# A change to a kernel

A Trainium2 kernel in Tile. Each change is traced through the code before it is run; then its result is given, and at the end why.

## The inputs

From the reference program:

~~~python
D_MODEL = 2048
BATCH = 1
SEQ = 256
DEPTH = 1
CHUNK = 64
N_META = 16
Q_BLOCK = 128
EPS = 1e-6
D_SSM = D_MODEL // 2
SSM_GROUP = 16
N_SSM_GROUPS = D_SSM // SSM_GROUP
SSM_STATE = 64
DT_MIN = 1e-3
DT_MAX = 1e-1
MLA_HEADS = 8
QK_NOPE = 128
QK_ROPE = 64
V_HEAD = 128
Q_LORA = 512
KV_LORA = 256
D_ATTN = MLA_HEADS * V_HEAD
ROPE_BASE = 10000.0
D_MIX = D_SSM + D_ATTN
D_IN = D_SSM + Q_LORA + KV_LORA + QK_ROPE
D_FF = 5504
CONV_W = 3
kernel_name = "hybrid_s5_mla_convffn_block"
_first_inputs = setup_inputs
_narrow_inputs = setup_inputs
~~~

The reference program's inputs, by name, type and shape:

~~~text
x: float32 [1, 256, 2048]
meta_tokens: float32 [16, 2048]
mix_norm: float32 [1, 2048]
w_in: float32 [1, 2048, 1856]
lam_re: float32 [1, 64, 64]
lam_im: float32 [1, 64, 64]
log_dt: float32 [1, 64]
b_re: float32 [1, 64, 64, 16]
b_im: float32 [1, 64, 64, 16]
c_re: float32 [1, 64, 16, 64]
c_im: float32 [1, 64, 16, 64]
d_skip: float32 [1, 1024]
w_glu: float32 [1, 1024, 1024]
b_glu: float32 [1, 1024]
q_a_norm: float32 [1, 512]
w_q_b: float32 [1, 512, 1536]
kv_a_norm: float32 [1, 256]
w_kv_b: float32 [1, 256, 2048]
out_norm_ssm: float32 [1, 1024]
out_norm_attn: float32 [1, 1024]
w_out: float32 [1, 2048, 2048]
ffn_norm: float32 [1, 2048]
w_up: float32 [1, 2048, 11008]
conv_w: float32 [1, 3, 5504]
conv_b: float32 [1, 5504]
w_down: float32 [1, 5504, 2048]
final_norm: float32 [2048]
~~~

## The kernel

This version passes the check below.

~~~python
import math
import numpy as np
import concourse.bass as bass
import concourse.tile as tile
from concourse import mybir
from concourse.masks import make_identity
F32 = mybir.dt.float32
F32R = mybir.dt.float32r
BF16 = mybir.dt.bfloat16
I32 = mybir.dt.int32
AF = mybir.ActivationFunctionType
ALU = mybir.AluOpType
AX = mybir.AxisListType
PSUM = bass.MemoryType.PSUM
P = 128
RAW_BUFS = 4
SPLIT_BUFS = 3
D = 2048
KT = D // P
SEQ = 256
META = 16
L = SEQ + META
T0 = META - 2
TG = L - T0
DS = 1024
ST = DS // P
QL = 512
KVL = 256
H = 8
NOPE = 128
ROPE = 64
VH = 128
FF = 5504
FT = FF // P
EPS = 1e-6
SCALE = 1.0 / math.sqrt(NOPE + ROPE)
NEG = -1.0e30
G = 64
C = 16
NQ = G // 2
Q = 4
NJ = L // Q
NT = G // 4
J0 = T0 // Q
NS = NJ - J0
TS = Q * NS
VEC = {}
_o = 0
for _n, _w in (("mix", 16), ("ffn", 16), ("fin", 16), ("qa", 4), ("kva", 2), ("ossm", 8),
               ("oattn", 8), ("bglu", 8), ("cw0", FT), ("cw1", FT), ("cw2", FT), ("cb", FT)):
    VEC[_n] = _o
    _o += _w
NV = _o
TWO_PI_A = 6.28125
TWO_PI_B = float((np.array([2 * math.pi - TWO_PI_A], np.float32).view(np.uint32) & np.uint32(0xFFFFF000)).view(np.float32)[0])
TWO_PI_C = float(np.float32(2 * math.pi - TWO_PI_A - TWO_PI_B))
MAGIC = 12582912.0
LN2_A = 0.693359375
LN2_B = math.log(2.0) - LN2_A
CB = 8
class Stream:
    def __init__(self, nc, pool, src):
        self.nc, self.pool, self.src = nc, pool, src
        self.total = src.shape[0]
        self.loaded, self.split, self.left, self.n = [], [], [], 0
        self.done, self.plain = 0, 29
    def load(self):
        n = self.n
        self.n += 1
        raw = self.pool.tile([P, CB, P], F32, name=f"raw{n}", tag="raw", bufs=RAW_BUFS)
        for i in range(2 if n == 0 else 1):
            part = slice(4 * i, 4 * i + 4) if n == 0 else slice(0, CB)
            dma = self.nc.sync.dma_start(out=raw[:, part].rearrange("p a b -> p (a b)"),
                                         in_=self.src[n][:, part.start * P:part.stop * P])
            self.last = dma.ins
        self.loaded.append(raw)
    def ahead(self, n):
        nc = self.nc
        while len(self.split) < n:
            if not self.loaded:
                if self.n == self.total:
                    return
                self.load()
            raw = self.loaded.pop(0)
            if len(self.split) + self.done < self.plain:
                self.split.append((raw, raw))
                continue
            wh = self.pool.tile([P, CB, P], F32R, name="wh", tag="wh", bufs=SPLIT_BUFS)
            wl = self.pool.tile([P, CB, P], F32R, name="wl", tag="wl", bufs=SPLIT_BUFS)
            nc.scalar.copy(out=wh, in_=raw)
            self.last_lo = nc.vector.tensor_tensor(out=wl, in0=raw, in1=wh.bitcast(F32), op=ALU.subtract).ins
            self.split.append((wh, wl))
    def chunk(self):
        self.ahead(1)
        self.done += 1
        return self.split.pop(0)
    def blocks(self, n):
        k = 0
        while k < n:
            if not self.left:
                wh, wl = self.chunk()
                self.left = [(wh[:, i], wl[:, i]) for i in range(CB)]
                self.ahead(self.look)
            m = min(len(self.left), n - k)
            part, self.left = self.left[:m], self.left[m:]
            yield k, part
            k += m
            self.tick((0.44 if self.done <= self.plain else 0.33) * m)
    def gemm_plain(self, ps, xs, start=True, stop=True):
        n = len(xs)
        for k, part in self.blocks(n):
            for i, (w, _) in enumerate(part):
                self.nc.tensor.matmul(ps, lhsT=w, rhs=xs[k + i], start=start and k + i == 0,
                                      stop=stop and k + i == n - 1)
    def gemm(self, ps, xs, start=True, stop=True):
        pe, n = self.nc.tensor, len(xs)
        for k, part in self.blocks(n):
            for i, (wh, wl) in enumerate(part):
                xh, xl = xs[k + i]
                pe.matmul(ps, lhsT=wh, rhs=xh, start=start and k + i == 0, stop=False)
                pe.matmul(ps, lhsT=wh, rhs=xl, start=False, stop=False)
            for i, (wh, wl) in enumerate(part):
                pe.matmul(ps, lhsT=wl, rhs=xs[k + i][0], start=False, stop=stop and k + i == n - 1)
    def gemm_half(self, ps, xs):
        for k, part in self.blocks(CB):
            for i, (w, _) in enumerate(part):
                for e in range(2):
                    self.nc.tensor.matmul(ps[64 * e:64 * e + 64], lhsT=w[:, 64 * e:64 * e + 64], rhs=xs[2 * (k + i) + e],
                                          start=k + i == 0, stop=k + i == CB - 1)
    def gemm_wide(self, ps, xs):
        pe, n = self.nc.tensor, len(xs)
        def heads(k, part):
            for i, (wh, wl) in enumerate(part):
                pe.matmul(ps, lhsT=wh, rhs=xs[k + i], start=k + i == 0, stop=k + i == n - 1)
        def tails(k, part):
            for i, (wh, wl) in enumerate(part):
                pe.matmul(ps[:, 0], lhsT=wl, rhs=xs[k + i][:, 0], start=False, stop=False)
        for k, part in self.blocks(n):
            for f in (heads, tails) if k == 0 else (tails, heads):
                f(k, part)
def body(tc, nc, A, out, dbg=None):
    from contextlib import ExitStack, nullcontext
    v, s, pe, gp = nc.vector, nc.scalar, nc.tensor, nc.gpsimd
    def dump(name, ap):
        if dbg and name in dbg:
            nc.sync.dma_start(out=dbg[name], in_=ap)
    with ExitStack() as top:
        const = top.enter_context(tc.tile_pool(name="const", bufs=1))
        wpool = top.enter_context(tc.tile_pool(name="wpool", bufs=1))
        pmm = top.enter_context(tc.tile_pool(name="pmm", bufs=1, space=PSUM))
        W = Stream(nc, wpool, A["w_stream"])
        def ps_mm(name):
            return pmm.tile([P, 512], F32, name=name, tag="mm", bufs=2)
        def ps_ax(name, tag="sc"):
            return pmm.tile([P, 512], F32, name=name, tag=tag, bufs=2)
        vec = const.tile([P, NV], F32, name="vec")
        hT = const.tile([P, KT, L], F32, name="hT")
        prm = const.tile([P, 3, NQ], F32, name="prm")
        BC = const.tile([P, 2, 2, NQ, C], F32, name="BC", tag="BC")
        Bp, Cp = BC[:, 0], BC[:, 1]
        dsk = const.tile([P, NT // 2, 2, C], F32, name="dsk")
        rot = const.tile([P, 2, L], F32, name="rot")
        def load(dst, src):
            nc.sync.dma_start(out=dst, in_=src)
        def load_h(k0, k1):
            load(hT[:, k0:k1, :], A["hT"][:, k0:k1, :])
        W.load()
        nc.scalar.dma_start(out=vec[:, 0:KT], in_=A["vecs"][:, 0:KT])
        load_h(0, 2)
        load_h(2, 4)
        W.load()
        load_h(4, 8)
        W.load()
        load(prm, A["ssm_lam"])
        W.load()
        load_h(8, 12)
        W.load()
        load_h(12, 16)
        W.load()
        def col(name, k):
            o = VEC[name] + k
            return vec[:, o:o + 1]
        ones = const.tile([P, P], F32, name="ones")
        v.memset(ones, 1.0)
        wm = ps_ax("warm")
        for _ in range(11):
            pe.matmul(wm[:, 0:P], lhsT=ones, rhs=ones, start=True, stop=True)
        ident = const.tile([P, P], F32, name="ident")
        make_identity(nc, ident)
        mq = const.tile([1, P], BF16, name="mq")
        gp.memset(mq, 0.0)
        gp.memset(mq[:, 0:64], 1.0)
        mneg = const.tile([1, 64], BF16, name="mneg")
        gp.memset(mneg, NEG)
        chains = []
        def tick(us):
            for c in list(chains):
                c[1] -= us
                while c[1] <= 0 and c in chains:
                    more = next(c[0], None)
                    if more is None:
                        chains.remove(c)
                    else:
                        c[1] += more
        def start(chain, us=0.0):
            chains.append([chain, us])
        def drain():
            while chains:
                tick(1.0)
        W.tick, W.look = tick, 0
        def rstd_cols(acc, n, width, nt, name, by_root=False):
            nb = width // nt
            ps = ps_ax(f"ps_{name}")
            for b in range(nb):
                pe.matmul(ps[0:nt, b:b + 1], lhsT=acc[:, b * nt:(b + 1) * nt], rhs=ones[:, 0:1],
                          start=True, stop=True)
            def tiny(i, dt=F32):
                return const.tile([P, 4], dt, name=f"{i}_{name}", tag=f"rs_{i}", bufs=2)[0:nt, 0:nb]
            m, y, z, y0 = tiny("m"), tiny("y"), tiny("z"), tiny("y0", I32)
            v.tensor_scalar(out=m, in0=ps[0:nt, 0:nb], scalar1=1.0 / n, scalar2=EPS, op0=ALU.mult, op1=ALU.add)
            if by_root:
                s.activation(out=z, in_=m, func=AF.Sqrt)
                v.reciprocal(out=y, in_=z)
                src = y
            else:
                v.tensor_scalar(out=y0, in0=m.bitcast(I32), scalar1=-0.5, scalar2=1597463007.0,
                                op0=ALU.mult, op1=ALU.add)
                src = y0.bitcast(F32)
            for _ in range(1 if by_root else 3):
                v.tensor_tensor(out=z, in0=src, in1=m, op=ALU.mult)
                v.scalar_tensor_tensor(out=z, in0=z, scalar=-0.5, in1=src, op0=ALU.mult, op1=ALU.mult)
                v.scalar_tensor_tensor(out=y, in0=z, scalar=1.5, in1=src, op0=ALU.add, op1=ALU.mult)
                src = y
            return y
        def rstd(acc, n, width, nt, name, got, wait=5.0, urgent=False):
            r = const.tile([P, L], F32, name=f"r_{name}", tag="rs_r", bufs=2)[:, :width]
            got.append(r)
            with tc.high_priority() if urgent else nullcontext():
                y = rstd_cols(acc, n, width, nt, name)
            yield wait
            with tc.high_priority() if urgent else nullcontext():
                ps = ps_ax(f"pb_{name}")
                for b in range(width // nt):
                    pe.matmul(ps[:, b * nt:(b + 1) * nt], lhsT=y[:, b:b + 1].to_broadcast([nt, P]),
                              rhs=ident[0:nt, 0:nt], start=True, stop=True)
                s.copy(out=r, in_=ps[:, :width])
        def preload(func, after):
            d = const.tile([1, 1], F32, name="tbl", tag="tbl")
            s.activation(out=d, in_=after, func=func)
        def square_add(acc, x, width, first, eng=v):
            sq = const.tile([P, L], F32, name="sq", tag="sq", bufs=2)[:, :width]
            s.activation(out=acc if first else sq, in_=x, func=AF.Square)
            if not first:
                eng.tensor_tensor(out=acc, in0=acc, in1=sq, op=ALU.add)
        MUL, ADD, SUB = ALU.mult, ALU.add, ALU.subtract
        def tt(o, a, b, op):
            v.tensor_tensor(out=o, in0=a, in1=b, op=op)
        mix = top.enter_context(ExitStack())
        s5x = ExitStack()
        s5 = s5x.enter_context(tc.tile_pool(name="s5", bufs=1))
        att = mix.enter_context(tc.tile_pool(name="att", bufs=1, side="right"))
        hgx = ExitStack()
        hgp = hgx.enter_context(tc.tile_pool(name="hg", bufs=1, side="right"))
        hg = hgp.tile([P, KT, L], F32, name="hg")
        u = s5.tile([P, ST, Q, NJ], F32, name="u", tag="u_nat")
        u4 = s5.tile([P, NT, 2, NJ], F32, name="u4", tag="u4")
        acc = const.tile([P, L], F32, name="ss_h", tag="ss", bufs=2)
        first = [ps_mm("pz0"), ps_mm("pz1"), ps_ax("pz2", "pt"), ps_ax("pz3", "pt")]
        for kq in range(4):
            ks = range(4 * kq, 4 * kq + 4)
            for k in ks:
                s.activation(out=hg[:, k], in_=hT[:, k], func=AF.Copy, scale=col("mix", k))
            for m in range(4):
                W.gemm_plain(first[m][:, :L], [hg[:, k] for k in ks], start=kq == 0, stop=kq == 3)
                square_add(acc, hT[:, 4 * kq + m], L, kq + m == 0, gp)
            if kq == 1:
                for t_, src in ((Bp, "ssm_b"), (Cp, "ssm_c")):
                    with tc.issue_after(W.last):
                        load(t_, A[src])
        got = []
        start(rstd(acc, D, L, 68, "h", got, 10.0, True), 4.0)
        def z_tile(m, ps):
            c0 = T0 if 8 <= m < 12 else 0
            (W.gemm_plain if m < 14 else W.gemm_half)(ps[:, :L - c0], [hg[:, k, c0:] for k in range(KT)])
            return ps
        first.append(z_tile(4, ps_ax("pz4", "py")))
        first.append(z_tile(5, ps_ax("pz5", "py")))
        load(vec[:, KT:], A["vecs"][:, KT:])
        load(dsk, A["ssm_d"])
        load(rot, A["rot"])
        drain()
        r0 = got[0]
        def small(name):
            return s5.tile([P, NQ], F32, name=name)
        def exp_exact(o, x, tag):
            xc, k, r, p = small(f"xc{tag}"), small(f"k{tag}"), small(f"rr{tag}"), small(f"pp{tag}")
            v.tensor_scalar(out=xc, in0=x, scalar1=-87.0, scalar2=89.0, op0=ALU.max, op1=ALU.min)
            v.tensor_scalar(out=k, in0=xc, scalar1=1.0 / math.log(2.0), scalar2=MAGIC, op0=MUL, op1=ADD)
            v.tensor_scalar(out=k, in0=k, scalar1=MAGIC, scalar2=None, op0=SUB)
            v.scalar_tensor_tensor(out=r, in0=k, scalar=-LN2_A, in1=xc, op0=MUL, op1=ADD)
            v.scalar_tensor_tensor(out=r, in0=k, scalar=-LN2_B, in1=r, op0=MUL, op1=ADD)
            v.tensor_scalar(out=p, in0=r, scalar1=1.0 / 5040.0, scalar2=None, op0=MUL)
            for f in (720.0, 120.0, 24.0, 6.0, 2.0, 1.0):
                v.scalar_tensor_tensor(out=p, in0=p, scalar=1.0 / f, in1=r, op0=ADD, op1=MUL)
            v.tensor_scalar(out=p, in0=p, scalar1=1.0, scalar2=None, op0=ADD)
            ki = s5.tile([P, NQ], I32, name=f"ki{tag}")
            v.tensor_scalar(out=ki, in0=k, scalar1=127.0, scalar2=8388608.0, op0=ADD, op1=MUL)
            tt(o, p, ki.bitcast(F32), MUL)
        lre, lim, ldt = prm[:, 0, :], prm[:, 1, :], prm[:, 2, :]
        dt_ = small("dt_")
        exp_exact(dt_, ldt, "d")
        mag, ar, ai = small("mag"), small("ar"), small("ai")
        tt(ar, lre, dt_, MUL)
        tt(ai, lim, dt_, MUL)
        n_, sn, cs = small("n_"), small("sn"), small("cs")
        v.tensor_scalar(out=n_, in0=ai, scalar1=1.0 / (2 * math.pi), scalar2=MAGIC, op0=MUL, op1=ADD)
        v.tensor_scalar(out=n_, in0=n_, scalar1=MAGIC, scalar2=None, op0=SUB)
        for c_ in (TWO_PI_A, TWO_PI_B, TWO_PI_C):
            v.scalar_tensor_tensor(out=ai, in0=n_, scalar=-c_, in1=ai, op0=MUL, op1=ADD)
        v.tensor_scalar(out=ai, in0=ai, scalar1=-3.1415925, scalar2=3.1415925, op0=ALU.max, op1=ALU.min)
        s.activation(out=sn, in_=ai, func=AF.Sin)
        s.activation(out=cs, in_=ai, func=AF.Sin, scale=0.5)
        preload(AF.Exp, cs[0:1, 0:1])
        exp_exact(mag, ar, "m")
        tt(cs, cs, cs, MUL)
        v.tensor_scalar(out=cs, in0=cs, scalar1=-2.0, scalar2=1.0, op0=MUL, op1=ADD)
        pw = s5.tile([P, 2, NQ, 5], F32, name="pw")
        gp.memset(pw[:, 0, :, 0:1], 1.0)
        gp.memset(pw[:, 1, :, 0:1], 0.0)
        a1r, a1i = small("a1r"), small("a1i")
        tt(a1r, mag, cs, MUL)
        tt(a1i, mag, sn, MUL)
        x1, x2 = small("x1"), small("x2")
        v.tensor_copy(out=pw[:, 0, :, 1], in_=a1r)
        v.tensor_copy(out=pw[:, 1, :, 1], in_=a1i)
        for k in (2, 3, 4):
            tt(x1, pw[:, 0, :, k - 1], a1r, MUL)
            tt(x2, pw[:, 1, :, k - 1], a1i, MUL)
            tt(pw[:, 0, :, k], x1, x2, SUB)
            tt(x1, pw[:, 0, :, k - 1], a1i, MUL)
            tt(x2, pw[:, 1, :, k - 1], a1r, MUL)
            tt(pw[:, 1, :, k], x1, x2, ADD)
        A4, A8, A16 = (s5.tile([P, 2, 2, NQ], F32, name=n) for n in ("A4", "A8", "A16"))
        gp.tensor_copy(out=A4[:, 0, 0], in_=pw[:, 0, :, 4])
        gp.tensor_copy(out=A4[:, 1, 0], in_=pw[:, 1, :, 4])
        pr_, pi_ = pw[:, 0, :, 4], pw[:, 1, :, 4]
        for a_ in (A8, A16):
            tt(x1, pr_, pr_, MUL)
            tt(x2, pi_, pi_, MUL)
            tt(a_[:, 0, 0], x1, x2, SUB)
            tt(x1, pr_, pi_, MUL)
            v.tensor_scalar(out=a_[:, 1, 0], in0=x1, scalar1=2.0, scalar2=None, op0=MUL)
            pr_, pi_ = a_[:, 0, 0], a_[:, 1, 0]
        for a_ in (A4, A8, A16):
            gp.tensor_copy(out=a_[:, 0, 1], in_=a_[:, 0, 0])
            gp.tensor_scalar(out=a_[:, 1, 1], in0=a_[:, 1, 0], scalar1=-1.0, scalar2=None, op0=MUL)
        den, cr, ci = small("den"), small("cr"), small("ci")
        tt(x1, lre, lre, MUL)
        tt(x2, lim, lim, MUL)
        tt(den, x1, x2, ADD)
        v.reciprocal(out=den, in_=den)
        nr = small("nr")
        v.tensor_scalar(out=nr, in0=a1r, scalar1=1.0, scalar2=None, op0=SUB)
        tt(x1, nr, lre, MUL)
        tt(x2, a1i, lim, MUL)
        tt(x1, x1, x2, ADD)
        tt(cr, x1, den, MUL)
        tt(x1, a1i, lre, MUL)
        tt(x2, nr, lim, MUL)
        tt(x1, x1, x2, SUB)
        tt(ci, x1, den, MUL)
        Bb = s5.tile([P, 2, NQ, C], F32, name="Bb")
        t1 = s5.tile([P, NQ, C], F32, name="t1", tag="U")
        crb = cr.unsqueeze(2).to_broadcast([P, NQ, C])
        cib = ci.unsqueeze(2).to_broadcast([P, NQ, C])
        tt(Bb[:, 0], Bp[:, 0], crb, MUL)
        tt(t1, Bp[:, 1], cib, MUL)
        tt(Bb[:, 0], Bb[:, 0], t1, SUB)
        tt(Bb[:, 1], Bp[:, 1], crb, MUL)
        tt(t1, Bp[:, 0], cib, MUL)
        tt(Bb[:, 1], Bb[:, 1], t1, ADD)
        v.tensor_scalar(out=Cp[:, 1], in0=Cp[:, 1], scalar1=-1.0, scalar2=None, op0=MUL)
        X = s5.tile([P, 2064], F32, name="X", tag="xl")[:, 0:2048].rearrange("p (b t r s i c) -> p b t r s i c",
                                                                          b=2, t=4, r=2, s=2, i=Q)
        lin = hgp.tile([P, 8, 2, 2, P], F32, name="lin")
        R = s5.tile([P, 2, NJ // 2, 2, 8], F32, name="R", tag="R")
        S = s5.tile([P, NJ, 2, NQ], F32, name="S", tag="S")
        Y = s5.tile([P, NQ, 2, Q, C], F32, name="Y", tag="Y")
        def products(a, bb, qs, n):
            ar_, ai_ = (x.unsqueeze(3).to_broadcast([P, 8, n, C]) for x in a)
            br_, bi_ = (bb[:, c_, qs].unsqueeze(2).to_broadcast([P, 8, n, C]) for c_ in range(2))
            T = s5.tile([P, 4, 8, n, C], F32, name="U", tag="U")
            T = [T[:, i] for i in range(4)]
            tt(T[0], br_, ar_, MUL)
            tt(T[1], bi_, ai_, MUL)
            tt(T[2], br_, ai_, MUL)
            tt(T[3], bi_, ar_, MUL)
            return T
        def ssm_y(b):
            qs = slice(8 * b, 8 * b + 8)
            T = products([pw[:, c_, qs, 0:Q] for c_ in range(2)], Cp, qs, Q)
            tt(Y[:, qs, 0], T[0], T[1], ADD)
            tt(Y[:, qs, 1], T[3], T[2], SUB)
        def ssm_spread():
            for x in range(8):
                t_lo, s2, g2 = x // 4, x // 2 % 2, x % 2
                for i in range(Q):
                    r = 64 * s2 + C * i
                    (nc.sync, nc.scalar)[i % 2].dma_start(out=u4[r:r + C, t_lo::2, g2, :], in_=u[C * x:C * x + C, :, i, :])
        def ssm_x(b):
            qs, X_ = slice(8 * b, 8 * b + 8), X[:, b % 2]
            T = products([pw[:, c_, qs, 4:0:-1] for c_ in range(2)], Bb, qs, 4)
            T = [t_.rearrange("p (t s) i c -> p t s (i c)", s=2) for t_ in T]
            Xv = X_.rearrange("p t r s i c -> p t r s (i c)")
            tt(Xv[:, :, 0], T[0], T[1], SUB)
            tt(Xv[:, :, 1], T[2], T[3], ADD)
            for e in range(2):
                pt = ps_ax(f"ptx{b}{e}", "pt")
                for t in range(2):
                    for c_ in range(2):
                        o_ = P * (2 * t + c_)
                        pe.transpose(pt[:, o_:o_ + P], X_[:, 2 * e + t, c_].rearrange("p s i c -> p (s i c)"), ident)
                s.copy(out=lin[:, 2 * b + e].rearrange("p t r n -> p (t r n)"), in_=pt)
        def ssm_in(b):
            ps = [ps_ax(f"psin{b}_{s2}", "py") for s2 in range(2)]
            for t in range(2):
                for c_ in range(2):
                    o_ = NJ * (2 * t + c_)
                    for s2 in range(2):
                        for g2 in range(2):
                            k_, n_ = slice(64 * s2, 64 * s2 + 64), slice(64 * g2, 64 * g2 + 64)
                            pe.matmul(ps[s2][n_, o_:o_ + NJ], lhsT=lin[k_, b, t, c_, n_], rhs=u4[k_, 2 * b + t, g2, :],
                                      start=True, stop=True)
            for s2 in range(2):
                s.copy(out=S[:, :, :, 4 * b + s2:4 * b + 4:2].rearrange("p j r t -> p t r j"),
                       in_=ps[s2][:, :4 * NJ].rearrange("p (t r j) -> p t r j", t=2, r=2))
        def ssm_pairs(b):
            qs = slice(4 * b, 4 * b + 8)
            for step, a_ in ((2, A4), (4, A8)):
                n = NJ // step
                to = S[:, step - 1::step, :, qs]
                for r in range(2):
                    tt(R[:, r, :n], S[:, step // 2 - 1::step, :, qs],
                       a_[:, r, :, qs].unsqueeze(1).to_broadcast([P, n, 2, 8]), MUL)
                tt(to, to, R[:, 0, :n], ADD)
                tt(to, to, R[:, 1, :n, ::-1], ADD)
        def ssm_scan():
            for j in range(7, NJ - 1, 4):
                pr_ = s5.tile([P, 2, 2, NQ], F32, name="pr_", tag="pr_", bufs=2)
                tt(pr_, S[:, j - 4].unsqueeze(1).to_broadcast([P, 2, 2, NQ]), A16, MUL)
                tt(S[:, j], S[:, j], pr_[:, 0], ADD)
                tt(S[:, j], S[:, j], pr_[:, 1, ::-1], ADD)
                yield 1.0
            F = s5.tile([P, 2, 8, 2, NQ], F32, name="F", tag="U")
            for lo, step, a_ in ((5, 4, A8), (2, 2, A4)):
                js = range(lo, NJ - 1, step)
                for j in js[::8]:
                    n = min(8, len(range(j, NJ - 1, step)))
                    hi = j + (n - 1) * step + 1
                    E, h_ = S[:, j:hi:step], step // 2
                    for r in range(2):
                        tt(F[:, r, :n], S[:, j - h_:hi - h_:step], a_[:, r].unsqueeze(1).to_broadcast([P, n, 2, NQ]), MUL)
                    tt(E, E, F[:, 0, :n], ADD)
                    tt(E, E, F[:, 1, :n, ::-1], ADD)
                    yield 3.0
        def rotate(dst, src, c0, w_):
            sw = att.tile([P, L], F32, name="sw", tag="sw", bufs=2)[:, :w_]
            for blk in range(4):
                a_, b_ = 32 * blk, 32 * (blk ^ 1)
                s.copy(out=sw[b_:b_ + 32], in_=src[a_:a_ + 32])
            tt(sw, sw, rot[:, 1, c0:c0 + w_], MUL)
            tt(dst, src, rot[:, 0, c0:c0 + w_], MUL)
            tt(dst, dst, sw, ADD)
        def norm_split(acc, src, n, width, feat, gname, hi, lo, tag, pace=0.0):
            got = []
            yield from rstd(acc, feat, width, {L: 68, TG: 86, TS: 65}[width], tag, got)
            r_ = got[0]
            for k in range(n):
                with tc.issue_after(W.last_lo) if pace else nullcontext():
                    v.scalar_tensor_tensor(out=src[:, k], in0=src[:, k], scalar=col(gname, k), in1=r_,
                                           op0=MUL, op1=MUL)
                if hi is not None:
                    s.copy(out=hi[:, k], in_=src[:, k])
                    tt(lo[:, k], src[:, k], hi[:, k].bitcast(F32), SUB)
                if pace:
                    yield pace
        def new_acc(tag, width):
            return const.tile([P, L], F32, name=f"ss_{tag}", tag="ss", bufs=2)[:, :width]
        def kernel_products(t):
            if t == 0:
                pk.extend(ps_ax(f"pk{g2}", "pt") for g2 in range(2))
            for s2 in range(2):
                q, r = 2 * t + s2, 32 * (2 * (t % 2) + s2)
                for c_ in range(2):
                    for g2 in range(2):
                        k_ = slice(64 * g2, 64 * g2 + 64)
                        pe.matmul(pk[g2][r:r + 32, 64 * (t // 2):64 * (t // 2) + 64],
                                  lhsT=Bb[k_, c_, 2 * t:2 * t + 2, :].rearrange("p s c -> p (s c)"),
                                  rhs=Y[k_, q, c_].rearrange("p k c -> p (k c)"), start=c_ == 0, stop=c_ == 1,
                                  tile_position=(64 * g2, r))
        def kernel_blocks():
            ks = s5.tile([P, NT // 2, 2, Q * C], F32, name="ks", tag="R")
            for g2 in range(2):
                src = pk[g2].rearrange("p (t k) -> p t k", k=Q * C)
                tt(ks[:, :, g2, 0:C], src[:, :, 0:C], dsk[:, :, g2], ADD)
                s.copy(out=ks[:, :, g2, C:], in_=src[:, :, C:])
            li.append(s5.tile([P, NT // 2, 2, P], F32, name="li0", tag="xl"))
            li.append(const.tile([P, NT // 2, 2, P], F32, name="li1", tag="BC"))
            for t_lo in range(2):
                gp.memset(li[t_lo], 0.0)
                for s2 in range(2):
                    r = 32 * (2 * t_lo + s2) + C * s2
                    for i in range(Q):
                        w_ = C * (Q - i)
                        o_ = 64 * s2 + C * i
                        load(li[t_lo][o_:o_ + C, :, :, o_:o_ + w_].rearrange("p t g n -> p (t g) n"),
                             ks[r:r + C, :, :, 0:w_].rearrange("p t g n -> p (t g) n"))
        pk, li = [], []
        W.look = SPLIT_BUFS - 1
        qa = att.tile([P, 4, TG], F32, name="qa", tag="qa")
        kva = att.tile([P, 2, L], F32, name="kva", tag="kva")
        kr = att.tile([P, L], F32, name="kr")
        qahl = att.tile([P, 2, 4, TG], F32R, name="qahl", tag="ybh")
        for m in range(15):
            c0 = T0 if 8 <= m < 12 else 0
            w_ = L - c0
            ps = first[m] if m < len(first) else z_tile(m, ps_mm(f"pz{m}"))
            dst = u[:, m] if m < 8 else qa[:, m - 8] if m < 12 else kva[:, m - 12] if m < 14 else kr
            if m < 8:
                tt(dst, ps[:, :L].rearrange("p (j i) -> p i j", i=Q), r0.rearrange("p (j i) -> p i j", i=Q), MUL)
            else:
                tt(dst, ps[:, :w_], r0[:, c0:], MUL)
            if m == 14:
                sw = att.tile([P, L], F32, name="sw", tag="sw", bufs=2)
                for e in range(2):
                    s.copy(out=sw[64 * e:64 * e + 64], in_=kr[64 - 64 * e:128 - 64 * e])
                tt(kr, kr, sw, ADD)
            if 8 <= m < 14:
                lo_ = 8 if m < 12 else 12
                if m == lo_:
                    acc = new_acc(f"z{m}", w_)
                square_add(acc, dst, w_, m == lo_)
            if m == 11:
                start(norm_split(acc, qa, 4, TG, QL, "qa", qahl[:, 0], qahl[:, 1], "qa"), 4.0)
            if m == 13:
                kvhl = att.tile([P, 2, 2, L], F32R, name="kvhl", tag="qa")
                kvh, kvl = kvhl[:, 0], kvhl[:, 1]
                start(norm_split(acc, kva, 2, L, KVL, "kva", kvh, kvl, "kva"), 4.0)
            if m == 5:
                ssm_x(0)
                ssm_x(1)
            if m == 6:
                ssm_x(2)
                ssm_x(3)
            if m in (7, 8):
                ssm_y(2 * (m - 7))
                ssm_y(2 * (m - 7) + 1)
            if m == 7:
                ssm_spread()
            for b in {9: (0, 1, 2), 10: (3, 4, 5), 11: (6, 7)}.get(m, ()):
                ssm_in(b)
                if b % 2:
                    ssm_pairs(b - 1)
            if m == 11:
                start(ssm_scan(), 0.0)
            if m >= 12:
                for t in range(6 * (m - 12), min(6 * (m - 12) + 6, NT)):
                    kernel_products(t)
        kernel_blocks()
        hgx.close()
        late = mix.enter_context(tc.tile_pool(name="late", bufs=1, side="right", reuse_waits="tile"))
        y4 = s5.tile([P, NT, 2, NJ], F32, name="y4", tag="u_nat")
        def ssm_out(b):
            py = [ps_ax(f"pyo{b}_{g2}", "pt") for g2 in range(2)]
            for g2 in range(2):
                for n in range(4):
                    t = 4 * b + n
                    pe.matmul(py[g2][:, n * NJ:(n + 1) * NJ], lhsT=li[t % 2][:, t // 2, g2, :], rhs=u4[:, t, g2, :],
                              start=n == 0, stop=False, skip_group_check=True)
            for n in range(4):
                for c_ in range(2):
                    for s2 in range(2):
                        q = 2 * (4 * b + n) + s2
                        for g2 in range(2):
                            k_ = slice(64 * g2, 64 * g2 + 64)
                            pe.matmul(py[g2][64 * s2:64 * s2 + 64, n * NJ + 1:(n + 1) * NJ],
                                      lhsT=Y[k_, q, c_].rearrange("p k c -> p (k c)"), rhs=S[k_, 0:NJ - 1, c_, q],
                                      start=False, stop=n == 3 and c_ == 1, skip_group_check=True)
            for g2 in range(2):
                s.activation(out=y4[:, 4 * b:4 * b + 4, g2, :],
                             in_=py[g2][:, :4 * NJ].rearrange("p (t j) -> p t j", t=4), func=AF.Gelu_apprx_tanh)
        def gather():
            for x in range(8):
                t_lo, s2, g2 = x // 4, x // 2 % 2, x % 2
                for i in range(Q):
                    r = 64 * s2 + C * i
                    (nc.sync, nc.scalar)[i % 2].dma_start(out=g[C * x:C * x + C, :, i, :], in_=y4[r:r + C, t_lo::2, g2, J0:])
        def gelu_split():
            for k in range(ST):
                s.copy(out=ghl[:, 0, k], in_=g[:, k].rearrange("p i j -> p (i j)"))
                tt(ghl[:, 1, k], g[:, k].rearrange("p i j -> p (i j)"), ghl[:, 0, k].bitcast(F32), SUB)
                yield 0.6
        krt = late.tile([P, L], F32, name="krt", tag="p_", bufs=2)
        rotate(krt, kr, 0, L)
        krr = att.tile([P, 2, L], F32, name="krr")
        gp.memset(krr, 0.0)
        for e in range(2):
            s.copy(out=krr[64 * e:64 * e + 64, e], in_=krt[64 * e:64 * e + 64])
        def ps_any(i):
            return ps_ax("pqkv", "py") if i // 2 % 2 else ps_mm("pqkv")
        qn = late.tile([P, H, TG], F32, name="qn", tag="n1")
        qr = att.tile([P, 4, TG], F32, name="qr")
        kn = late.tile([P, H, L], F32, name="kn", tag="n2")
        for m in range(12):
            ps = ps_any(m)
            W.gemm(ps[:, :TG], [(qahl[:, 0, k], qahl[:, 1, k]) for k in range(4)])
            if m < 8:
                s.copy(out=qn[:, m], in_=ps[:, :TG])
            else:
                rotate(qr[:, m - 8], ps[:, :TG], T0, TG)
            if m == 4:
                drain()
            if m >= 4 and m % 2 == 0:
                ssm_out(m // 2 - 2)
        g = s5.tile([P, ST, Q, NS], F32, name="g", tag="Y")
        gather()
        preload(AF.Exp, y4[0:1, NT - 1, 1, NJ - 1:NJ])
        ghl = s5.tile([P, 2, ST, TS], F32R, name="ghl", tag="S")
        start(gelu_split(), 16.0)
        for h in range(H):
            ps = ps_any(h)
            W.gemm(ps[:, :L], [(kvh[:, k], kvl[:, k]) for k in range(2)])
            s.copy(out=kn[:, h], in_=ps[:, :L])
        scm = ps_ax("scm")
        for h in range(H):
            o_ = scm[0:2, 16 * h:16 * h + 16]
            pe.matmul(o_, lhsT=qn[:, h, 0:2], rhs=kn[:, h, 0:META], start=True, stop=False)
            pe.matmul(o_, lhsT=qr[:, h // 2, 0:2], rhs=krr[:, h % 2, 0:META], start=False, stop=True)
        pm = late.tile([2, H, META], F32, name="pm")
        mx8 = late.tile([2, H], F32, name="mx8")
        scv = scm[0:2, 0:P].rearrange("p (h k) -> p h k", h=H)
        v.reduce_max(out=mx8, in_=scv, axis=AX.X)
        tt(pm, scv, mx8.unsqueeze(2).to_broadcast([2, H, META]), SUB)
        s.activation(out=pm, in_=pm, func=AF.Exp, scale=SCALE)
        v.reduce_sum(out=mx8, in_=pm, axis=AX.X)
        v.reciprocal(out=mx8, in_=mx8)
        wv = [[w_.rearrange("p n c -> p (n c)") for w_ in W.chunk()] for _ in range(2)]
        KB = ((0, 72), (72, 72), (144, 128))
        V = late.tile([P, 3, H * VH], F32, name="V", tag="V")
        for b, (t0, n) in enumerate(KB):
            for half in range(2):
                ps = ps_any(2 * b + half)
                cs_ = slice(512 * half, 512 * half + 512)
                for k in range(2):
                    xs = slice(t0, t0 + n)
                    pe.matmul(ps[:n], lhsT=kvh[:, k, xs], rhs=wv[k][0][:, cs_], start=k == 0, stop=False)
                    pe.matmul(ps[:n], lhsT=kvl[:, k, xs], rhs=wv[k][0][:, cs_], start=False, stop=False)
                    pe.matmul(ps[:n], lhsT=kvh[:, k, xs], rhs=wv[k][1][:, cs_], start=False, stop=k == 1)
                s.copy(out=V[:n, b, cs_], in_=ps[:n])
                tick(1.4)
        ybh = att.tile([P, H, TG], F32R, name="ybh", tag="ybh")
        ybl = s5.tile([P, H, TG], F32R, name="ybl", tag="xl")
        pmz = att.tile([2, H, P], F32, name="pmz", tag="qa")
        gp.memset(pmz, 0.0)
        tt(pmz[:, :, 0:META], pm, mx8.unsqueeze(2).to_broadcast([2, H, META]), MUL)
        BL = ((0, 144, 80, 2), (144, 272, 208, 130))
        prob, pTs, pys = {}, {}, {}
        def scores(h):
            sc = ps_ax(f"sc{h}")
            for c0, n, mk, q0 in BL:
                o_ = sc[:, c0:c0 + n]
                pe.matmul(o_, lhsT=qn[:, h, q0:q0 + P], rhs=kn[:, h, 0:n], start=True, stop=False)
                pe.matmul(o_, lhsT=qr[:, h // 2, q0:q0 + P], rhs=krr[:, h % 2, 0:n], start=False, stop=False)
                pe.matmul(sc[:, c0 + mk:c0 + n], lhsT=mq, rhs=mneg, start=False, stop=True)
            st = late.tile([P, 3, 2], F32, name="st", tag="st", bufs=3)
            p_ = late.tile([P, 416], F32, name="p_", tag="p_", bufs=2)
            for b, (c0, n, mk, q0) in enumerate(BL):
                v.reduce_max(out=st[:, 0, b:b + 1], in_=sc[:, c0:c0 + n], axis=AX.X)
            v.tensor_scalar(out=st[:, 1], in0=st[:, 0], scalar1=-SCALE, scalar2=None, op0=MUL)
            for b, (c0, n, mk, q0) in enumerate(BL):
                e_ = s.activation(out=p_[:, c0:c0 + n], in_=sc[:, c0:c0 + n], func=AF.Exp, scale=SCALE,
                                  bias=st[:, 1, b:b + 1], accum_out=st[:, 2, b:b + 1])
            v.reciprocal(out=st[:, 0], in_=st[:, 2])
            for b, (c0, n, mk, q0) in enumerate(BL):
                s.activation(out=p_[:, c0:c0 + n], in_=p_[:, c0:c0 + n], func=AF.Copy, scale=st[:, 0, b:b + 1])
            prob[h] = p_
            if h in (5, 7):
                with tc.issue_after(e_.ins):
                    W.ahead(h // 2 - 1)
        def turn(h):
            p_ = prob.pop(h)
            pt1, py = ps_ax(f"pt{h}", "pt"), ps_ax(f"py{h}", "py")
            for kb in range(2):
                for b in range(2):
                    pe.transpose(pt1[0:72, 256 * kb + P * b:256 * kb + P * b + P],
                                 p_[:, BL[b][0] + 72 * kb:BL[b][0] + 72 * kb + 72], ident)
            pe.transpose(py[:, 382:510], p_[:, 288:416], ident)
            pe.matmul(py[:, 510:512], lhsT=pmz[:, h, :], rhs=ident[0:2, 0:2], start=True, stop=True)
            pT = late.tile([P, 642], F32, name="pT", tag="pT", bufs=2)
            s.copy(out=pT[0:72, 130:642], in_=pt1[0:72])
            v.tensor_copy(out=pT[:, 0:130], in_=py[:, 382:512])
            pTs[h], pys[h] = pT, py
        def values(h):
            pT, py = pTs.pop(h), pys.pop(h)
            hs = slice(h * VH, (h + 1) * VH)
            pe.matmul(py[:, 0:TG], lhsT=V[0:72, 0, hs], rhs=pT[0:72, P:P + TG], start=True, stop=False)
            pe.matmul(py[:, 2:TG], lhsT=V[0:72, 1, hs], rhs=pT[0:72, P + TG:], start=False, stop=False)
            pe.matmul(py[:, P + 2:TG], lhsT=V[:, 2, hs], rhs=pT[:, 0:P], start=False, stop=True)
            square_add(yacc, py[:, 0:TG], TG, h == 0)
            s.activation(out=ybh[:, h], in_=py[:, 0:TG], func=AF.Copy, scale=col("oattn", h))
            v.scalar_tensor_tensor(out=ybl[:, h], in0=py[:, 0:TG], scalar=col("oattn", h),
                                   in1=ybh[:, h].bitcast(F32), op0=MUL, op1=SUB)
            if h == H - 1:
                preload(AF.Sigmoid, ybh[0:1, h, 0:1].bitcast(F32))
        yacc = new_acc("yb", TG)
        for h in range(H + 2):
            if h < H:
                scores(h)
            tick(1.4)
            if 1 <= h <= H:
                turn(h - 1)
            tick(1.4)
            if h >= 2:
                values(h - 2)
            tick(1.4)
        drain()
        got_y = []
        start(rstd(yacc, DS, TG, 86, "yb", got_y, 5.0, True), 2.0)
        def w_out(xh, xl, ds_, then=None):
            for d in ds_:
                ps = ps_mm("po")
                w_ = xh.shape[-1]
                W.gemm(ps[:, :w_], [(xh[:, k], xl[:, k]) for k in range(8)])
                if w_ == TG:
                    o_ = late.tile([P, TG], F32, name="o_", tag="pT", bufs=2)
                    tt(o_, ps[:, :TG], got_y[0], MUL)
                    tt(hT[:, d, T0:], hT[:, d, T0:], o_, ADD)
                else:
                    o_ = hT[:, d, Q * J0:].rearrange("p (j i) -> p i j", i=Q)
                    tt(o_, o_, ps[:, :TS].rearrange("p (i j) -> p i j", i=Q), ADD)
                if then:
                    then(d)
        ya = late.tile([P, ST, TS], F32, name="ya", tag="n1")
        acc = new_acc("ya", TS)
        for m in range(ST):
            ps = ps_mm("pg")
            W.gemm(ps[:, :TS], [(ghl[:, 0, k], ghl[:, 1, k]) for k in range(8)])
            sg = late.tile([P, TS], F32, name="sg", tag="p_", bufs=2)
            s.activation(out=sg, in_=ps[:, :TS], func=AF.Sigmoid, bias=col("bglu", m))
            tt(ya[:, m], g[:, m].rearrange("p i j -> p (i j)"), sg, MUL)
            if m == ST - 1:
                preload(AF.Silu, sg[0:1, 0:1])
            square_add(acc, ya[:, m], TS, m == 0)
        yah = late.tile([P, ST, TS], F32R, name="yah", tag="n2")
        yal = late.tile([P, ST, TS], F32R, name="yal", tag="V")
        start(norm_split(acc, ya, ST, TS, DS, "ossm", yah, yal, "ya", 1.2), 4.0)
        w_out(ybh, ybl, range(16))
        drain()
        s5x.close()
        upx = ExitStack()
        up = upx.enter_context(tc.tile_pool(name="up", bufs=1, reuse_waits="tile"))
        h2 = up.tile([P, KT, 2, TG], F32R, name="h2")
        h2h, h2l = h2[:, :, 0], h2[:, :, 1]
        acc = const.tile([P, L], F32, name="ss_f", tag="ss", bufs=2)[:, :TG]
        def split_h2(k):
            s.activation(out=h2h[:, k], in_=hT[:, k, T0:], func=AF.Copy, scale=col("ffn", k))
            v.scalar_tensor_tensor(out=h2l[:, k], in0=hT[:, k, T0:], scalar=col("ffn", k),
                                   in1=h2h[:, k].bitcast(F32), op0=MUL, op1=SUB)
            square_add(acc, hT[:, k, T0:], TG, k == 0)
        w_out(yah, yal, range(16), split_h2)
        mix.close()
        fp = top.enter_context(tc.tile_pool(name="ffn", bufs=1, side="right", reuse_waits="tile"))
        mm = fp.tile([P, FT, 2, SEQ], F32R, name="mm")
        got = []
        start(rstd(acc, D, TG, 86, "f", got), 3.0)
        for f in range(FT):
            psg = ps_ax("pu0", "pt")[:, :TG]
            W.gemm(psg, [(h2h[:, k], h2l[:, k]) for k in range(KT)])
            psv = ps_mm("pu1").rearrange("p (s t) -> p s t", s=2)
            W.gemm_wide(psv, [h2[:, k, :, 2:] for k in range(KT)])
            r2 = got[0]
            gt = up.tile([P, TG], F32, name="gt", tag="gt", bufs=2)
            tt(gt, psg, r2, MUL)
            cv = up.tile([P, SEQ], F32, name="cv", tag="cv", bufs=2)
            v.tensor_scalar(out=cv, in0=gt[:, 0:SEQ], scalar1=col("cw0", f), scalar2=col("cb", f),
                            op0=MUL, op1=ADD)
            for w_ in (1, 2):
                v.scalar_tensor_tensor(out=cv, in0=gt[:, w_:w_ + SEQ], scalar=col(f"cw{w_}", f), in1=cv,
                                       op0=MUL, op1=ADD)
            s.activation(out=cv, in_=cv, func=AF.Silu)
            vl = up.tile([P, SEQ], F32, name="vl", tag="vl", bufs=2)
            s.copy(out=vl, in_=psv[:, 1])
            tt(vl, psv[:, 0], vl, ADD)
            tt(vl, vl, r2[:, 2:], MUL)
            tt(vl, vl, cv, MUL)
            s.copy(out=mm[:, f, 0], in_=vl)
            tt(mm[:, f, 1], vl, mm[:, f, 0].bitcast(F32), SUB)
        upx.close()
        acc = const.tile([P, L], F32, name="ss_o", tag="ss", bufs=2)[:, :SEQ]
        for d in range(KT):
            ps = ps_mm("pd").rearrange("p (s t) -> p s t", s=2)
            h3 = hT[:, d, META:]
            if d < KT - 1:
                W.gemm_wide(ps, [mm[:, f] for f in range(FT)])
                tt(h3, h3, ps[:, 1], ADD)
            else:
                W.gemm(ps[:, 0], [(mm[:, f, 0], mm[:, f, 1]) for f in range(FT)])
            tt(h3, h3, ps[:, 0], ADD)
            square_add(acc, h3, SEQ, d == 0)
            if d == 0:
                preload(AF.Sqrt, acc[0:1, 0:1])
            v.tensor_scalar(out=h3, in0=h3, scalar1=col("fin", d), scalar2=None, op0=MUL)
        with tc.high_priority():
            r3 = rstd_cols(acc, D, SEQ, P, "o", True)
        with tc.tile_pool(name="res", bufs=1, reuse_waits="tile") as rp:
            for d4 in range(4):
                for tb in range(2):
                    pt = ps_ax(f"pf{d4}{tb}", ("pt", "py", "mm", "sc")[d4])
                    for d in range(4):
                        pe.transpose(pt[:, d * P:(d + 1) * P],
                                     hT[:, 4 * d4 + d, META + P * tb:META + P * tb + P], ident)
                    o = rp.tile([P, 512], F32, name="o", tag=f"o{d4}{tb}")
                    if tb:
                        s.activation(out=o, in_=pt, func=AF.Copy, scale=r3[:, tb:tb + 1])
                    else:
                        v.tensor_scalar(out=o, in0=pt, scalar1=r3[:, tb:tb + 1], scalar2=None, op0=MUL)
                    nc.sync.dma_start(out=out[P * tb:P * tb + P, 512 * d4:512 * d4 + 512], in_=o)
def layout(x, meta_tokens, mix_norm, w_in, lam_re, lam_im, log_dt, b_re, b_im, c_re, c_im, d_skip, w_glu, b_glu,
           q_a_norm, w_q_b, kv_a_norm, w_kv_b, out_norm_ssm, out_norm_attn, w_out, ffn_norm, w_up, conv_w, conv_b,
           w_down, final_norm):
    f = np.ascontiguousarray
    A = {}
    h = np.concatenate([meta_tokens, x[0]], axis=0)
    A["hT"] = f(h.T.reshape(KT, P, L).transpose(1, 0, 2))
    def blocks(w, cols):
        w = w[:, cols]
        k, m = w.shape
        return w.reshape(k // P, P, m // P, P).transpose(2, 0, 1, 3).reshape(-1, P, P)
    ar = np.arange
    wz = blocks(w_in[0], ar(0, 1792)).reshape(14, 2, 8, P, P)
    parts = [wz[:4].reshape(4, 4, 4, P, P).transpose(1, 0, 2, 3, 4).reshape(64, P, P), wz[4:].reshape(-1, P, P)]
    wk = w_in[0][:, 1792:].reshape(KT // 2, 2, P, 64)
    parts.append(wk.transpose(0, 2, 1, 3).reshape(KT // 2, P, P))
    hd = ar(H)[:, None]
    qn = (hd * 192 + ar(128)[None]).ravel()
    qr = (hd * 192 + 128 + ar(64)[None]).ravel()
    parts.append(blocks(w_q_b[0], np.concatenate([qn, qr])))
    parts.append(blocks(w_kv_b[0], (hd * 256 + ar(128)[None]).ravel()))
    wv = w_kv_b[0][:, (hd * 256 + 128 + ar(128)[None]).ravel()]
    parts.append(wv.reshape(2, P, 8, P).transpose(0, 2, 1, 3).reshape(16, P, P))
    wa = blocks(w_out[0][DS:], ar(D))
    parts += [blocks(w_glu[0], ar(DS)), wa]
    parts.append(blocks(w_out[0][:DS], ar(D)))
    parts.append(blocks(w_up[0], (ar(FT)[:, None, None] * P + ar(2)[None, :, None] * FF
                                  + ar(P)[None, None, :]).ravel()))
    parts.append(blocks(w_down[0], ar(D)))
    ws = np.concatenate(parts, axis=0)
    n = ws.shape[0] // CB
    A["w_stream"] = f(ws.reshape(n, CB, P, P).transpose(0, 2, 1, 3).reshape(n, P, CB * P))
    def vc(a):
        return a.reshape(-1, P).T
    cw = conv_w[0]
    A["vecs"] = f(np.concatenate([vc(mix_norm[0]), vc(ffn_norm[0]), vc(final_norm), vc(q_a_norm[0]),
                                  vc(kv_a_norm[0]), vc(out_norm_ssm[0]), vc(out_norm_attn[0]), vc(b_glu[0]),
                                  vc(cw[0]), vc(cw[1]), vc(cw[2]), vc(conv_b[0])], axis=1))
    def st(a):
        a = a.reshape((NQ, 2, 64) + a.shape[2:])
        return a.transpose((1, 2, 0) + tuple(range(3, a.ndim))).reshape((P, NQ) + a.shape[3:])
    A["ssm_lam"] = f(np.stack([st(lam_re[0]), st(lam_im[0]), st(np.repeat(log_dt[0][:, None], 64, axis=1))], axis=1))
    A["ssm_b"] = f(np.stack([st(b_re[0]), st(b_im[0])], axis=1))
    A["ssm_c"] = f(np.stack([st(c_re[0].transpose(0, 2, 1)), st(c_im[0].transpose(0, 2, 1))], axis=1))
    d = d_skip[0].reshape(NT // 2, 2, 2, 2, C)
    dm = np.zeros((2, 2, 2, C, NT // 2, 2, C), np.float32)
    for c in range(C):
        for s2 in range(2):
            dm[:, s2, s2, c, :, :, c] = d[:, :, s2, :, c].transpose(1, 0, 2)
    A["ssm_d"] = f(dm.reshape(P, NT // 2, 2, C))
    pos = np.arange(L, dtype=np.float32)
    inv = (1.0 / (np.float32(10000.0) ** (np.arange(0, ROPE, 2, dtype=np.float32) / np.float32(ROPE)))).astype(np.float32)
    ang = (inv[:, None] * pos[None, :]).astype(np.float64)
    cos, sin = np.cos(ang).astype(np.float32), np.sin(ang).astype(np.float32)
    A["rot"] = f(np.stack([np.concatenate([cos] * 4), np.concatenate([-sin, sin, -sin, sin])], axis=1))
    return A
def kernel(**inputs):
    import concourse.bacc as bacc
    from concourse.bass_utils import run_bass_kernel_spmd
    arrays = layout(**{k: np.asarray(a) for k, a in inputs.items()})
    nc = bacc.Bacc("TRN2", target_bir_lowering=False, num_devices=1, dynamic_dma_scratch_size=1024)
    aps = {k: nc.dram_tensor(f"in_{k}", a.shape, mybir.dt.from_np(a.dtype), kind="ExternalInput").ap()
           for k, a in arrays.items()}
    o = nc.dram_tensor("out_dram", (SEQ, D), F32, kind="ExternalOutput").ap()
    with tile.TileContext(nc, schedule_with_timeline_sim=True) as tc:
        body(tc, nc, aps, o)
    r = run_bass_kernel_spmd(nc, [{f"in_{k}": a for k, a in arrays.items()}], core_ids=[0])
    res = r.results[0]["out_dram"]
    return np.ascontiguousarray(res.reshape(1, SEQ, D))
~~~

## The check

Each version is built for the chip and then run in the instruction-level simulator with its race detector on. The run must end, and the outputs must be finite and agree with the reference within bounds. A version can fail by a data race, a semaphore race, a deadlock, NaN or inf, wrong values, a read of memory that it has not written, or a refusal by the build. The simulator fills memory that was never written with NaN and refuses most reads of bytes that still belong to an earlier tile. Tile gives a tile its slot at its first write; tiles of one tag take their slots in the order in which the code first writes them, while other ready work may be reordered; a deadlock over slots is found when the kernel is built.

## Change 1, to the kernel above

~~~diff
--- before.py
+++ after.py
@@ -450,7 +450,7 @@
                 tt(pr_, S[:, j - 4].unsqueeze(1).to_broadcast([P, 2, 2, NQ]), A16, MUL)
                 tt(S[:, j], S[:, j], pr_[:, 0], ADD)
                 tt(S[:, j], S[:, j], pr_[:, 1, ::-1], ADD)
-                yield 1.0
+                yield 0.8
             F = s5.tile([P, 2, 8, 2, NQ], F32, name="F", tag="U")
             for lo, step, a_ in ((5, 4, A8), (2, 2, A4)):
                 js = range(lo, NJ - 1, step)
@@ -462,7 +462,7 @@
                         tt(F[:, r, :n], S[:, j - h_:hi - h_:step], a_[:, r].unsqueeze(1).to_broadcast([P, n, 2, NQ]), MUL)
                     tt(E, E, F[:, 0, :n], ADD)
                     tt(E, E, F[:, 1, :n, ::-1], ADD)
-                    yield 3.0
+                    yield 2.0
         def rotate(dst, src, c0, w_):
             sw = att.tile([P, L], F32, name="sw", tag="sw", bufs=2)[:, :w_]
             for blk in range(4):
@@ -618,15 +618,6 @@
                 s.copy(out=qn[:, m], in_=ps[:, :TG])
             else:
                 rotate(qr[:, m - 8], ps[:, :TG], T0, TG)
-            if m == 4:
-                drain()
-            if m >= 4 and m % 2 == 0:
-                ssm_out(m // 2 - 2)
-        g = s5.tile([P, ST, Q, NS], F32, name="g", tag="Y")
-        gather()
-        preload(AF.Exp, y4[0:1, NT - 1, 1, NJ - 1:NJ])
-        ghl = s5.tile([P, 2, ST, TS], F32R, name="ghl", tag="S")
-        start(gelu_split(), 16.0)
         for h in range(H):
             ps = ps_any(h)
             W.gemm(ps[:, :L], [(kvh[:, k], kvl[:, k]) for k in range(2)])
@@ -659,7 +650,6 @@
                 s.copy(out=V[:n, b, cs_], in_=ps[:n])
                 tick(1.4)
         ybh = att.tile([P, H, TG], F32R, name="ybh", tag="ybh")
-        ybl = s5.tile([P, H, TG], F32R, name="ybl", tag="xl")
         pmz = att.tile([2, H, P], F32, name="pmz", tag="qa")
         gp.memset(pmz, 0.0)
         tt(pmz[:, :, 0:META], pm, mx8.unsqueeze(2).to_broadcast([2, H, META]), MUL)
@@ -720,26 +710,33 @@
             if 1 <= h <= H:
                 turn(h - 1)
             tick(1.4)
+            if h == 2:
+                drain()
+                ybl = s5.tile([P, H, TG], F32R, name="ybl", tag="U")
             if h >= 2:
                 values(h - 2)
             tick(1.4)
-        drain()
+            if 2 <= h < 6:
+                ssm_out(h - 2)
+            if h == 5:
+                g = s5.tile([P, ST, Q, NS], F32, name="g", tag="Y")
+                gather()
+                ghl = s5.tile([P, 2, ST, TS], F32R, name="ghl", tag="S")
+                start(gelu_split(), 18.0)
         got_y = []
         start(rstd(yacc, DS, TG, 86, "yb", got_y, 5.0, True), 2.0)
-        def w_out(xh, xl, ds_, then=None):
-            for d in ds_:
-                ps = ps_mm("po")
-                w_ = xh.shape[-1]
-                W.gemm(ps[:, :w_], [(xh[:, k], xl[:, k]) for k in range(8)])
-                if w_ == TG:
-                    o_ = late.tile([P, TG], F32, name="o_", tag="pT", bufs=2)
-                    tt(o_, ps[:, :TG], got_y[0], MUL)
-                    tt(hT[:, d, T0:], hT[:, d, T0:], o_, ADD)
-                else:
-                    o_ = hT[:, d, Q * J0:].rearrange("p (j i) -> p i j", i=Q)
-                    tt(o_, o_, ps[:, :TS].rearrange("p (i j) -> p i j", i=Q), ADD)
-                if then:
-                    then(d)
+        def project(xh, xl, ps):
+            w_ = xh.shape[-1]
+            W.gemm(ps[:, :w_], [(xh[:, k], xl[:, k]) for k in range(8)])
+            return ps
+        def add_attn(d, ps):
+            o_ = late.tile([P, TG], F32, name="o_", tag="pT", bufs=2)
+            tt(o_, ps[:, :TG], got_y[0], MUL)
+            tt(hT[:, d, T0:], hT[:, d, T0:], o_, ADD)
+        ahead = [project(ybh, ybl, ps_ax("po", t_)) for t_ in ("py", "py", "pt")]
+        drain()
+        for d, ps in enumerate(ahead):
+            add_attn(d, ps)
         ya = late.tile([P, ST, TS], F32, name="ya", tag="n1")
         acc = new_acc("ya", TS)
         for m in range(ST):
@@ -754,7 +751,8 @@
         yah = late.tile([P, ST, TS], F32R, name="yah", tag="n2")
         yal = late.tile([P, ST, TS], F32R, name="yal", tag="V")
         start(norm_split(acc, ya, ST, TS, DS, "ossm", yah, yal, "ya", 1.2), 4.0)
-        w_out(ybh, ybl, range(16))
+        for d in range(len(ahead), KT):
+            add_attn(d, project(ybh, ybl, ps_mm("po")))
         drain()
         s5x.close()
         upx = ExitStack()
@@ -767,7 +765,11 @@
             v.scalar_tensor_tensor(out=h2l[:, k], in0=hT[:, k, T0:], scalar=col("ffn", k),
                                    in1=h2h[:, k].bitcast(F32), op0=MUL, op1=SUB)
             square_add(acc, hT[:, k, T0:], TG, k == 0)
-        w_out(yah, yal, range(16), split_h2)
+        for d in range(KT):
+            ps = project(yah, yal, ps_mm("po"))
+            o_ = hT[:, d, Q * J0:].rearrange("p (j i) -> p i j", i=Q)
+            tt(o_, o_, ps[:, :TS].rearrange("p (i j) -> p i j", i=Q), ADD)
+            split_h2(d)
         mix.close()
         fp = top.enter_context(tc.tile_pool(name="ffn", bufs=1, side="right", reuse_waits="tile"))
         mm = fp.tile([P, FT, 2, SEQ], F32R, name="mm")
@@ -849,7 +851,7 @@
     wv = w_kv_b[0][:, (hd * 256 + 128 + ar(128)[None]).ravel()]
     parts.append(wv.reshape(2, P, 8, P).transpose(0, 2, 1, 3).reshape(16, P, P))
     wa = blocks(w_out[0][DS:], ar(D))
-    parts += [blocks(w_glu[0], ar(DS)), wa]
+    parts += [wa[:24], blocks(w_glu[0], ar(DS)), wa[24:]]
     parts.append(blocks(w_out[0][:DS], ar(D)))
     parts.append(blocks(w_up[0], (ar(FT)[:, None, None] * P + ar(2)[None, :, None] * FF
                                   + ar(P)[None, None, :]).ravel()))
~~~

### Trace

1. The hunks in order.
- `ssm_scan` yields: 1.0 becomes 0.8 and 3.0 becomes 2.0, which moves emission points only.
- Query loop: `drain()` at m == 4, the four `ssm_out` calls, `g`, `gather`, the Exp preload, `ghl` and `start(gelu_split(), 16.0)` leave.
- `ybl`: tag "xl" becomes tag "U", and the tile is created at h == 2.
- Attention loop: `drain()` at h == 2, `ssm_out(h - 2)` for h = 2..5, then `g`, `gather` and `ghl` at h == 5 with delay 18.0. The closing `drain()` moves.
- `w_out` splits into `project` and `add_attn`. Three projections go early into PSUM tags py, py, pt.
- The remaining 13 attention projections and 16 SSM projections are written as loops.
- `layout`: `wa[:24]`, then the GLU blocks, then `wa[24:]`.

2. Does removing the m == 4 drain leave `kvhl` unwritten when the key loop reads `kvh`? The chain starts after m == 13 with 4.0. Blocks before the queries: 64 + 160 + 8 = 232 = 29 chunks, so m == 14 ticks 0.44*8 = 3.52, leaving 0.48. Each query gemm has 4 blocks at 0.33, which is 1.32. After m=0 the count is -0.84, so the first part of `rstd` runs and `yield wait` adds 5.0, giving 4.16. Then come 2.84, 1.52, 0.20, and at m=4 it is -1.12. The rest runs with pace 0, so `if pace: yield pace` never stops it. `kvhl` is fully emitted inside the m=4 gemm, before the h loop.

3. The qa chain: started after m == 11 with 4.0. The two ticks of 3.52 in m=12 give 0.48 and -3.04, plus 5.0 is 1.96. The first tick of m=13 gives -1.56, and the chain finishes. `qahl` is written before the first query gemm.

4. Is the scan finished before `ssm_out(0)` reads `S`? Its yields are 15 for j = 7..63, then two groups for range(5,67,4) and five for range(2,67,2), in all 15*0.8 + 7*2.0 = 26. The ticks offered are 17.6 in m=12..14, then 15.84 in the queries, so it ends there. Whatever remained would be emitted by the `drain()` at h == 2, which stands before `ssm_out(0)` in the code. The generator body and its operands are otherwise unchanged.

5. Slots of tag "U". Holders in code order: `t1`, the product tiles, `F`, then `ybl`. `F` is allocated inside the scan. Could `ybl` be asked for before `F`? `drain()` precedes `ybl = s5.tile(... tag="U")`, and the first write is in `values(0)`, later in that iteration. `F`'s last readers are DVE adds with no dependence on `ybl`, so the slot frees. The closure `values` reads the name `ybl`; its first call is at h == 2, after the assignment. "xl" keeps `X` and `li0` alone, so `li0` is no longer displaced while `ssm_out` still needs it at h = 2..5. `li1` sits in "BC" with no later tenant.

6. Space. `ybl` is 8*258*4 = 8256 bytes; the products are 4*8*4*16*4 = 8192. "U" grows by 64, and "xl" stays 8256 because of `X` at 2064 floats. Sum per partition:
- const about 38408, wpool 16384 + 24576 = 40960.
- s5: 8704*2 + 3200 + 1280 + 1536 + 4096 + 8256*2 + 4352 + 17408 + 16384 + 1024 = 83200.
- att: 4352 + 2176 + 1088 + 8256 + 2176 + 2176 + 4128 = 24352.
- late: 8320 + 8704 + 12288 + 3328 + 5184 + 512 + 32 + 96 = 38464.

The total is about 225384. The Trainium skill's SBUF page gives 224 KiB = 229376 active; less the kernel's 1024 scratch this is 228352. About 2.9 KiB remains after the growth. `make_identity` scratch is unseen, but the earlier version held it too and the difference is only 64 bytes.

7. Other s5 tags. "u_nat": `y4` is first written in `ssm_out(0)`; `u` was last read by `ssm_spread` at m == 7. "Y": `g` is created after `ssm_out(3)`, the last reader of `Y`. "S": `ghl` likewise comes after the last read of `S`. The h == 5 block stands after the `if 2 <= h < 6` call, so b = 0,1,2,3 are all emitted before `gather`. `y4[..., J0:]` is therefore complete for all 16 t.

8. PSUM in the attention loop. At iteration 2, `turn(1)` takes one "pt" and one "py"; `values(0)` uses the py of `turn(0)`. Then `ssm_out(0)` takes two "pt" tiles. Their previous holders are pt1 of turns 0 and 1, each read by `s.copy` in its own `turn`. Neither copy waits on `ssm_out`. Next, `turn(2)` takes a "pt" slot freed by a Gelu activation whose matmuls precede it. At h=5 the same holds. No cycle appears. The `ssm_out` accumulation has its own bank per g2 tile, with the one start at n == 0 covering all 128 partitions. The PSUM page says that clears the whole bank's bits in those quadrants, so n = 1..3 overwrite and the Y products then add. The interleaved attention groups sit in other live tiles.

9. Queues. Half of `gather` is issued from ACT; those DMAs wait for the Gelu writes and for `Y`'s PE readers. The PE work up to `ssm_out(3)` needs from ACT only work emitted earlier. Sync's half waits on the same things, and `ssm_out(3)` needs no later weight load.

10. ACT functions now alternate Exp and Gelu. The ScalarE page says the compiler back end puts a load before every activation that needs one, so the dropped preload costs time, not values.

11. Early projections. `ybh` and `ybl` for h = 0..7 are written by `values(7)` at h == 9. `rstd(yacc…)` starts at 2.0: project 0 ticks 2.64, giving -0.64, then 4.36; project 1 gives 1.72; project 2 gives -0.92, which completes it. `got_y[0]` exists before `add_attn`, and `drain()` guarantees it. `gelu_split` has 18.0 - 12*1.4 = 1.2 left, starts during project 0, and is drained before the GLU reads `ghl`.

12. Could the three held banks starve something? Tags py, py, pt are held until `add_attn`. The chains drained in between allocate only `ps_ax` default "sc". The previous py holders (turns 6 and 7) were read in `values(6)` and `values(7)`. `rstd` depends on none of the held banks. `o_` in "pT" follows the pT tiles of turns 6 and 7, whose last reads are already emitted.

13. Weight order. `blocks` makes 8 blocks per output tile, so `wa[:24]` is d = 0,1,2, matching `ahead`. The GLU follows with 64 blocks for m = 0..7, then `wa[24:]` is d = 3..15, matching `range(len(ahead), KT)`. Every piece (24, 64, 104) is a multiple of 8, so chunk edges agree. The prefetches at h = 5 and 7 keep stream order.

14. The tail. `norm_split` for ya needs 4 + 5 + 8*1.2 = 18.6 and gets 13*2.64 = 34.3, with a `drain()` before `s5x.close()`. `ybl`, `g` and `ghl` are last read before that close. The SSM loop adds 260 columns from Q*J0 = 12, then `split_h2(d)`, as `w_out` did.

15. Weighing. No fault was found. The riskiest new access is the key loop's read of `kvh` without the old drain; step 2 closes it at the m = 4 tick. Next is `ybl` in "U" behind `F`, closed by the `drain()` just before its allocation. The forecast is a pass, with leftover risk in unseen slot scheduling and the thin SBUF margin.

Verdict before the run: it passes the check (chance of passing: 90 in 100).

### Result

The version passed the check. It also gave the right result on a Trainium2 chip.

## Why change 1 passed

A near version deadlocked:

~~~text
DeadlockException: Deadlock detected!
Tile raw43_2377 (needed by I-2378, InstDMACopy from kernel.py::73) is waiting for a slot of tag 'raw' of pool 'wpool' (bufs=4); all of that tag's slots are held by raw39_2070, raw40_2226, raw41_2281, raw42_2338.
Tile ybl_1764 (needed by I-1848, InstTensorScalarPtr from kernel.py::702) is waiting for a slot of tag 'xl' of pool 's5' (bufs=1); all of that tag's slots are held by li0_1292.
Tile py2_1911 (needed by I-1916, InstMatmult from kernel.py::688) is waiting for a slot of tag 'py' of pool 'pmm' (bufs=2); all of that tag's slots are held by py0_1804, py1_1832.
[cut]
~~~

From that version to this one:

~~~diff
--- before.py
+++ after.py
@@ -651,5 +651,4 @@
                 tick(1.4)
         ybh = att.tile([P, H, TG], F32R, name="ybh", tag="ybh")
-        ybl = s5.tile([P, H, TG], F32R, name="ybl", tag="xl")
         pmz = att.tile([2, H, P], F32, name="pmz", tag="qa")
         gp.memset(pmz, 0.0)
@@ -712,9 +711,10 @@
                 turn(h - 1)
             tick(1.4)
+            if h == 2:
+                drain()
+                ybl = s5.tile([P, H, TG], F32R, name="ybl", tag="U")
             if h >= 2:
                 values(h - 2)
             tick(1.4)
-            if h == 2:
-                drain()
             if 2 <= h < 6:
                 ssm_out(h - 2)
~~~

The place most easily broken is the slot behind `ybl`. `values(0)` writes it at h == 2, before `ssm_out(0)`, and PE reads `li[t % 2]`, hence `li0`, through `ssm_out(3)` at h == 5.

The near version declared `ybl` with `tag="xl"`. Its message has `ybl_1764` waiting for `xl`, held by `li0_1292`, and `py2_1911` waiting for `py0_1804` and `py1_1832`. The code closes the cycle:
- The `ybl` write also reads `py0`, so `py0` stays held.
- PE cannot start `py2` in `turn(2)`.
- `ssm_out(3)`, the last reader of `li0`, comes behind it through `turn(4)`: its `pt` tiles are first written after that of `turn(4)`, and the `p_` that `turn(4)` reads waits for a slot that `turn(2)` or `turn(3)` must free.

The `raw43_2377` wait is likely a consequence; the message is cut.

Here `ybl = s5.tile(..., tag="U")` follows `F`, whose readers are scan DVE adds with no need of `ybl`. `drain()` before it guarantees that order. By count the scan needs 15*0.8 + 7*2.0 = 26, against 17.6 + 15.84 = 33.44 offered before the key loop, so the tag change is the decisive line and the moved `drain()` a guard. "U" grows from 8192 to 8256 bytes. The rule, a one-slot tag waits for its holder's last reader, comes from the message and the code.

The trace in hindsight. The forecast was right. Step 5 decided it: `ybl` follows `F` in "U", and "`li0` is no longer displaced while `ssm_out` still needs it". Step 8 adds the PSUM side.

The tick counts of steps 2 to 4, 11 and 14, the space sum of 225384 bytes and the chunk edges of step 13 recount as stated.

Step 15 ranked the `kvh` read above `ybl`; that is a judgement, and the near run points to `ybl`. Step 6 rested partly on the unseen scratch of `make_identity`, and step 10 on back-end table loads. The build and simulator pass settles the space and slot doubts, and the correct chip result settles the table loads for this kernel.

To carry over. When a consumer of a one-slot tag is moved later than the first write of that tag's next tile, check that the old tile's last reader does not wait, through data or through slots taken in code order, for work that needs the new tile's write. When choosing another tag, check that the previous holder is emitted first and is freed without the new tile.
